# A change to a kernel

A Trainium2 kernel in raw Bass. Each change is traced through the code before it is run; then its result is given, and at the end why.

## The inputs

From the reference program:

~~~python
D_MODEL = 1024
BATCH = 1
SEQ = 256
DEPTH = 2
D_MIX = D_MODEL
MLA_HEADS = 8
NOPE_DIM = 64
ROPE_DIM = 32
V_DIM = 64
QK_DIM = NOPE_DIM + ROPE_DIM
Q_RANK = 256
KV_RANK = 128
MLA_WIDTH = MLA_HEADS * V_DIM
LRU_WIDTH = D_MIX - MLA_WIDTH
LRU_BLOCKS = 8
LRU_BLOCK = LRU_WIDTH // LRU_BLOCKS
CONV_WIDTH = 4
LRU_C = 8.0
IN_SPLITS = (Q_RANK, Q_RANK + KV_RANK, Q_RANK + KV_RANK + ROPE_DIM,
             Q_RANK + KV_RANK + ROPE_DIM + LRU_WIDTH)
IN_COLS = Q_RANK + KV_RANK + ROPE_DIM + 2 * LRU_WIDTH
D_FF = 2816
N_EXPERTS = 8
TOP_K = 2
D_FF_EXPERT = 3584
N_DENSE = (DEPTH + 1) // 2
N_MOE = DEPTH // 2
ROPE_THETA = 10000.0
Q_BLOCK = 128
EPS = 1e-6
kernel_name = "hymba_mla_rglru_moe_adaln_trunk"
~~~

The reference program's inputs, by name, type and shape:

~~~text
x: float32 [1, 256, 1024]
c: float32 [1, 1024]
positions: int32 [1, 256]
w_ada: float32 [2, 2, 1024, 3072]
b_ada: float32 [2, 2, 3072]
norm_gain: float32 [2, 2, 1024]
w_in: float32 [2, 1024, 1440]
latent_gain: float32 [2, 384]
w_q_up: float32 [2, 256, 768]
w_kv_up: float32 [2, 128, 1024]
q_gain: float32 [2, 96]
k_gain: float32 [2, 96]
conv_w: float32 [2, 4, 512]
conv_b: float32 [2, 512]
w_a: float32 [2, 8, 64, 64]
b_a: float32 [2, 512]
w_x: float32 [2, 8, 64, 64]
b_x: float32 [2, 512]
lru_lambda: float32 [2, 512]
out_gain: float32 [2, 1024]
w_out: float32 [2, 1024, 1024]
ffn_w_gate: float32 [1, 1024, 2816]
ffn_w_up: float32 [1, 1024, 2816]
ffn_w_down: float32 [1, 2816, 1024]
router_w: float32 [1, 1024, 8]
moe_w_gate: float32 [1, 8, 1024, 3584]
moe_w_up: float32 [1, 8, 1024, 3584]
moe_w_down: float32 [1, 8, 3584, 1024]
~~~

## The kernel

This version passes the check below. Parts that the changes do not touch are left out, as marked.

~~~python
from contextlib import ExitStack
import numpy as np
import concourse.bass as bass
from concourse import mybir
from concourse.alu_op_type import AluOpType as ALU
F32 = mybir.dt.float32
F32R = mybir.dt.float32r
I32 = mybir.dt.int32
U32 = mybir.dt.uint32
ACT = mybir.ActivationFunctionType
AX = mybir.AxisListType.X
P = 128
# ... lines 13 to 15 left out
GELU_B = float(np.sqrt(2.0 / np.pi))
# ... lines 17 to 21 left out
def cody_waite():
    c1 = 6.28125
    c2 = float(np.round((TWO_PI - c1) * 2.0 ** 21) / 2.0 ** 21)
    return c1, c2, float(np.float32(TWO_PI - c1 - c2))
def trunk(nc, x_in, c_in, pos_in, w_ada, b_ada, norm_gain, w_in, latent_gain, w_q_up, w_kv_up, q_gain, k_gain,
          conv_w, conv_b, w_a, b_a, w_x, b_x, lru_lambda, out_gain, w_out, ffn_gate, ffn_up, ffn_down,
          router_w, moe_gate, moe_up, moe_down, out):
    _, SEQ, D = x_in.shape
# ... lines 30 to 43 left out
    NE = router_w.shape[2]
    D_FFE = moe_gate.shape[3]
    LAT = Q_RANK + KV_RANK + ROPE
    NT = SEQ // P
    KD = D // P
# ... lines 49 to 53 left out
    SCALE = float(QK) ** -0.5
    assert NT == 2 and KD == 8 and LT == 4 and H == 8 and V == 64 and D_FF % FW == 0 and D_FFE % EW == 0
    assert DEPTH == 2 and Q_RANK == 256 and KV_RANK == 128
    inv_freq = [float(np.float32(1e4) ** np.float32(-2 * i / ROPE)) for i in range(HALF)]
    with ExitStack() as ctx:
        def sb(name, cols, dt=F32):
            return ctx.enter_context(nc.sbuf_tensor(name, [P, cols], dt))
        def two_views(name, cols):
            with nc.sbuf_tensor(f"{name}_r", [P, cols], F32R) as rounded:
                pass
            return sb(name, cols), rounded
        sems = {}
        def sem(name):
            if name not in sems:
                sems[name] = ctx.enter_context(nc.semaphore(name))
            return sems[name]
        ps = ctx.enter_context(nc.psum_tensor("ps", [P, 8, 512], F32))
        PIECE = KD * EW
        HALFP = PIECE // 2
        arena = sb("arena", SLOTS * PIECE)
        CELL = 3 * D
# ... lines 75 to 77 left out
        x = sb("x", NT * D)[:, :].rearrange("p (t d) -> p t d", t=NT)
        hT, hTr = (v[:, :].rearrange("p (k n) -> p k n", k=KD) for v in two_views("hT", KD * SEQ))
        F, Fr = two_views("F", 3724)
        ident = sb("ident", P)
        identr = ctx.enter_context(nc.sbuf_tensor("identr", [P, P], F32R))
        gainc = sb("gainc", 6)
        nm2 = sb("nm2", 2 * LT)
        ones = sb("ones", P)
        zero = sb("zero", 2)
        iota = sb("iota", SEQ + 1)
        colA = sb("colA", 126)
        colB = sb("colB", 96)
        adav = sb("adav", 4 * 24)[:, :].rearrange("p (a n) -> p a n", a=4)
        adaA = sb("adaA", 4 * KD)[:, :].rearrange("p (a n) -> p a n", a=4)
        cact = sb("cact", KD)
        hb = sb("hb", 16)
        m2ls = sb("m2ls", 2 * LT)
        st = sb("st", 48)
        rs = sb("rs", 48)
        mx = sb("mx", 2 * H)
        den = sb("den", 2 * H)
        mark = sb("mark", 16)
        posm = sb("posm", NT * NE)[:, :].rearrange("p (t e) -> p t e", t=NT)
# ... lines 101 to 106 stand in the diff
        wl = splitr[:, SPLITS * HALFP:].rearrange("p (s n) -> p s n", s=SPLITS)
        tokens, tokensr = two_views("tokens", 3 * D)
        def part(buf, at, *dims):
            n = int(np.prod(dims))
            v = buf[:, at:at + n]
            if len(dims) == 1:
                return v
            names = "abcd"[:len(dims)]
            return v.rearrange(f"p ({' '.join(names)}) -> p {' '.join(names)}",
                               **{k: d for k, d in zip(names[1:], dims[1:])})
        xn = part(F, 0, NT, D)
        gr = part(F, 0, LT, SEQ)
        cT = part(F, 1024, 3, SEQ)
        xp = part(F, 1792, LT, SEQ + TAPS - 1)
        maskr = part(Fr, 2828, P)
        mask = part(F, 2956, P)
        gains = part(F, 3084, 4, ROPE)
        rt = part(F, 3212, 2, NT, 2, ROPE)
        cs = part(F, 3468, NT, 2, HALF)
        rw = part(F, 3532, KD, NE)
        tri = part(F, 3596, P)
# ... lines 128 to 141 left out
        osb = part(F, 1792, NT, H, V)
        yx = part(F, 1792, 2, 512)
# ... lines 144 to 154 left out
        f_tg = part(F, 0, FT * SEQ)
        f_hid = part(F, FT * SEQ, FT * SEQ)
        hh = part(tokensr, 0, KD, SEQ)
        hl = hTr
        fh = part(tokensr, KD * SEQ, 2, FT * SEQ)
        fl = part(Fr, 2 * FT * SEQ, 2, FT * SEQ)
        hTh = part(tokensr, 0, KD, P)
        hTl = part(tokensr, KD * P, KD, P)
        fTs = part(tokensr, 2 * KD * P, 2, EFT * P)
        hnat = part(F, 0, NT, D)
        e_tg = part(F, 2048, EW)
        e_hid = part(F, 2560, EW)
        fTs_last = part(Fr, 2048, 2, EFT * P)
# ... lines 168 to 175 stand in the diff
        rowbuf = part(work, 12800, 512)
        cpad = part(work, 17728, KD, 63)
        pick = part(work, 18232, 8)
        gacc = lq.rearrange("p i n -> p (i n)")
        ynat = hT[:, 0:KD // 2, :].rearrange("p k n -> p (k n)")
        moe_gate_acc = part(tokens, 2 * D, D)
        moe_gate_bias = tokens[0:1, 0:D]
        gate_row = hT[:, KD // 2:KD, :].rearrange("p k n -> p (k n)")
        pos_i = sb("pos_i", NT, I32)
        pos_f = sb("pos_f", NT)
# ... lines 186 to 190 left out
        def place(cell, cols):
            if cell < CELLS:
                return arena[:, cell * CELL:cell * CELL + cols]
            if cell < TOKENS:
                return split[:, (cell - SPLIT0) * CELL:(cell - SPLIT0) * CELL + cols]
            return tokens[:, 0:cols]
# ... lines 197 to 211 left out
        GATE = (((0, 1, 1, 2 * D), (1, 1, 2, 2 * D), (2, 1, TOKENS, 2 * D), (3, 3, 5, 0), (6, 2, 6, 0)),
# ... lines 213 to 258 left out
        for kind, a, i, cell, _ in fills:
# ... lines 260 to 262 left out
        for kind, a, i, cell, _ in late:
# ... lines 264 to 292 left out
        COUNT = 2 * TABLE
# ... lines 294 to 302 left out
        def bank2(b, n=2):
            return ps[:, b:b + n, :].rearrange("p b n -> p (b n)")
# ... lines 305 to 314 left out
        def _(sp):
            sp.dma_start(x[:, :, :], x_in[0].rearrange("(t p) d -> p t d", p=P)).then_inc(sem("x_in"), 16)
            def piece(i, e):
# ... lines 318 to 320 left out
                if kind == "d":
                    src = moe_down[0, es, c * EW:(c + 1) * EW, :].rearrange("e (f p) n -> p (e f) n", p=P)
                    dst = part(arena, at, EFT, D)
# ... lines 324 to 328 left out
            for n, (kind, a, i, cell, waits) in enumerate(fills):
# ... lines 330 to 336 left out
                if kind == "ffn":
                    f = slice(i * FW, (i + 1) * FW)
                    for u, src, dims in (("g", ffn_gate[0][:, f].rearrange("(k p) f -> p k f", p=P), (KD, FW)),
                                         ("u", ffn_up[0][:, f].rearrange("(k p) f -> p k f", p=P), (KD, FW)),
                                         ("d", ffn_down[0][f, :].rearrange("(f p) n -> p f n", p=P), (FT, D))):
# ... lines 342 to 350 left out
                elif kind == "bias":
                    sp.dma_start(gate_home(a), b_ada[a // 2, a % 2, 2 * D:].unsqueeze(0).broadcast_to([P, D]))\
# ... lines 353 to 357 left out
                elif kind == "wout":
                    n = min(3, KD - 3 * i)
                    sp.dma_start(part(place(cell, n * D), 0, n, D),
                                 w_out[a, i * 3 * P:(i * 3 + n) * P, :].rearrange("(k p) n -> p k n", p=P))\
                        .then_inc(s, 16)
                else:
                    sp.dma_start(wq, w_q_up[a].rearrange("(k p) n -> p k n", p=P)).then_inc(s, 16)
                    sp.dma_start(wkv, w_kv_up[a]).then_inc(s, 16)
                    for g, w in enumerate((w_a, w_x)):
                        pair = w[a].rearrange("(i two) r c -> two r i c", two=2)
                        for two in range(2):
                            r = slice(64 * two, 64 * two + 64)
# ... lines 370 to 377 left out
            sp.wait_ge(sem("meta"), 1)
            passes = sp.value_load(meta[0:1, COUNT:COUNT + 1], min_val=NE, max_val=2 * NE)
            AHEAD = (SPLITS + 1) // 2
            rest(1, sp.value_load(meta[0:1, 1:2], min_val=0, max_val=NE - 1), 0, AHEAD)
            with sp.Fori(1, passes) as p:
                e, e_next = (sp.value_load(meta[0:1, bass.ds(q, 1)], min_val=0, max_val=NE - 1) for q in (p, p + 1))
# ... lines 384 to 390 left out
        def _(pool):
# ... lines 392 to 410 left out
            for l in range(DEPTH):
# ... lines 412 to 417 left out
                    pool.wait_ge(sem("setup"), 2)
                g.memset(wbd[:, 0, :, :], 0.0).then_inc(sem("pad"), 1)
                g.memset(wbd[:, 1, :, :], 0.0).then_inc(sem("pad"), 1)
                g.memset(xp[:, :, 0:TAPS - 1], 0.0).then_inc(sem("pad"), 1)
                pool.wait_ge(sem("pad"), 3 * (l + 1))
                g.memset(mark[:, 0:1], 0.0).then_inc(sem("wbd_zero"), 1)
                if l == 0:
                    for kind, a, k, cell, waits in late:
                        for name, value in waits:
                            pool.wait_ge(sem(name), value)
                        if kind == "gate":
                            dst, src = gate_piece(a, k)
                            g.dma_start(dst, src).then_inc(sem("late_gate_in"), 16)
                            continue
                        if kind == "bias":
                            g.dma_start(ffn_gate_bias, b_ada[0, 1, 2 * D:].unsqueeze(0))\
                                .then_inc(sem("late_bias_in"), 16)
                            continue
                        g.dma_start(place(cell, 3 * D), w_ada[a // 2, a % 2, k * P:(k + 1) * P, :])\
                            .then_inc(late_sem(cell), 16)
            pool.wait_ge(sem("ada_red"), 4)
            g.dma_start(moe_gate_bias, b_ada[1, 1, 2 * D:].unsqueeze(0)).then_inc(sem("late_bias_in"), 16)
            pool.wait_ge(sem("hnat_ps"), 2)
            g.memset(swT, 0.0).then_inc(sem("no_outputs"), 1)
            g.memset(ynat, 0.0).then_inc(sem("no_outputs"), 1)
            g.iota(w_row[:, :, 1:2], pattern=[[P, NT], [1, 1]], base=0, channel_multiplier=1,
                   allow_small_or_imprecise_dtypes=True).then_inc(sem("no_outputs"), 1)
            pool.wait_ge(sem("no_outputs"), 3)
            g.memset(mark[:, 3:4], 0.0).then_inc(sem("y_sb"), 1)
            pool.wait_ge(sem("hnat"), 2)
            g.dma_start(h_rows.rearrange("(t p) d -> p t d", p=P), hnat).then_inc(sem("late_bias_in"), 16)
            pool.wait_ge(sem("meta"), 1)
# ... lines 450 to 459 stand in the diff
            tr = nc.tensor.transpose
            def ada_rows(k):
                w = place(wait_fill(pe, "ada", 0, k), 2 * D)
                for r in range(4):
                    last = mm(ps[32 * r:32 * r + 32, 7, :], cpad[:, k, 31 - r:63 - r], w[:, 512 * r:512 * r + 512],
                              start=k == 0, stop=k == KD - 1, skip_group_check=True)
                last.then_inc(sem("ada_row"), 1)
            def row_columns(rows, bank):
                for i in range(4):
                    last = mm(ps[:, bank, 8 * i:8 * i + 8], rows[:, i * P:(i + 1) * P], pick, start=True, stop=True)
                return last
            def ada_columns(acc, js, bank, last_step):
                pe.wait_ge(sem("ada_step"), last_step)
                for j in js:
                    last = mm(ps[:, bank, j:j + 96], acc[:, j * P:(j + 1) * P], ones[:, 0:96],
# ... lines 475 to 488 left out
            def gate_row_sums(acc, bank):
                for half in range(2):
                    last = mm(ps[:, bank + half, :], ones[:, :], acc[:, 512 * half:512 * half + 512], start=True, stop=True)
# ... lines 492 to 504 left out
            def mixer(l):
# ... lines 506 to 516 left out
                else:
                    tile_transposes(2, 0)
                    pe.wait_ge(sem("x_new"), 2 * NT)
                    gate_row_sums(place(0, CELL)[:, 2 * D:], 6)
# ... lines 521 to 526 left out
                def latents(t, k):
                    return mm(ps[:, 4 + t, 0:LAT], hT[:, k, t * P:(t + 1) * P], win(k, 0, LAT),
                              start=(k == 0), stop=(k == KD - 1), skip_group_check=True)
                def recurrent(which, k):
                    b0 = (6, 0)[which]
                    for i in range(LT):
                        c0 = LAT + which * LRU + i * P
                        last = mm(ps[:, b0 + i // 2, (i % 2) * SEQ:(i % 2 + 1) * SEQ], win(k, c0, c0 + P),
# ... lines 535 to 622 left out
                pe.wait_ge(sem("xr"), l + 1)
# ... lines 624 to 663 left out
                parts = [part(place(wait_fill(pe, "wout", l, i), 3 * D), 0, 3, D) for i in range(3)]
# ... lines 665 to 689 left out
            def dense():
                norm_transposes(1, lambda: ada_reduce(place(TOKENS, 3 * D), 2 * KD, 0, step["ada", 1, KD - 1]))
                def triple(out_, w, xh, xl, first, last_):
                    h, lo = (s[:, w[0], w[1]:w[1] + P] for s in (wh, wl))
                    mm(out_, h, xh, start=first, stop=False, skip_group_check=True)
                    mm(out_, h, xl, start=False, stop=False, skip_group_check=True)
                    return mm(out_, lo, xh, start=False, stop=last_, skip_group_check=True)
                def down_triple(out_, xh, xl, at, first, last_):
                    b, c0 = at
                    h, lo = wh[:, b, c0:c0 + 512], wl[:, b, c0:c0 + 512]
                    mm(out_, xh, h, start=first, stop=False, skip_group_check=True)
                    mm(out_, xh, lo, start=False, stop=False, skip_group_check=True)
                    return mm(out_, xl, h, start=False, stop=last_, skip_group_check=True)
                for n, (kind, c) in enumerate(units):
                    if n == len(units) - 1:
# ... lines 705 to 707 left out
                        ada_reduce(place(0, 3 * D), 2 * KD, 0, step["ada", 2, KD - 1])
                    pe.wait_ge(sem("f_lo"), n + 1)
                    if kind == "d":
                        pe.wait_ge(sem("fl"), c + 1)
                        for t in range(NT):
                            for half in range(2):
                                for f in range(FT):
                                    fs = slice(f * SEQ + t * P, f * SEQ + (t + 1) * P)
                                    last = down_triple(ps[:, 4 + 2 * t + half, :], fh[:, c % 2, fs], fl[:, c % 2, fs],
                                                       (n % SPLITS, f * D + half * 512), c == 0 and f == 0,
# ... lines 718 to 731 left out
            def experts():
                def logits(t):
                    for k in range(KD):
                        last = mm(ps[:, 2 + t, 0:NE], hT[:, k, t * P:(t + 1) * P], rw[:, k, :],
# ... lines 736 to 738 left out
                for i in range(SPLITS):
                    mm(ps[:, 0, 0:1], ident[:, :], zero[:, 0:1], start=True, stop=True).then_inc(sem("w_used"), 1)
# ... lines 741 to 752 left out
                    last.then_inc(sem("hnat_ps"), 1)
                pe.wait_ge(sem("chosen"), 1)
                both = rs[:, 0:NT * NE]
                first = rs[:, 0:NE].unsqueeze(1).broadcast_to([P, 2, NE])
                mm(ps[:, 2, 0:2 * NE], tri, both, start=True, stop=False, skip_group_check=True)
                mm(ps[:, 2, NE:3 * NE].rearrange("p (a e) -> p a e", a=2), ones[:, :], first, start=False, stop=False,
                   skip_group_check=True)
                mm(ps[:, 2, 2 * NE:3 * NE], ones[:, :], rs[:, NE:2 * NE], start=False, stop=True, skip_group_check=True)\
# ... lines 761 to 763 left out
                pe.wait_ge(sem("meta"), 1)
                weights(0)
                pe.wait_ge(sem("gate_row"), 2)
                passes = pe.value_load(meta[0:1, COUNT:COUNT + 1], min_val=NE, max_val=2 * NE)
                with pe.Fori(0, passes) as p:
                    one_pass(p)
                last_spread(passes)
            def gather(p):
                pe.wait_ge(sem("sel"), p + 1)
                for k in range(KD):
                    for t in range(NT):
                        last = mm(ps[:, 2 + k // 4, (k % 4) * P:(k % 4 + 1) * P], hnat[:, t, k * P:(k + 1) * P],
# ... lines 776 to 778 left out
            def slot_rows(p):
                pe.wait_ge(sem("sel"), p + 1)
                for t in range(NT):
                    last = mm(ps[:, 7, 0:1], sel[:, t, :], w_row[:, t, 1:2], start=(t == 0), stop=(t == NT - 1))
# ... lines 783 to 789 left out
            def weights(p):
                for t in range(NT):
                    tr(ps[:, 7, t * P:(t + 1) * P], sel[:, t, :], ident[:, :])
                for t in range(NT):
# ... lines 794 to 809 stand in the diff
                for t in range(NT):
                    for half in range(2):
                        mm(ps[:, 2 - 2 * t + half, :], swT[:, t * P:(t + 1) * P],
                           ynat[:, half * 512:(half + 1) * 512], start=True, stop=True)\
                            .then_inc(sem("last_ps"), 1)
            def one_pass(p):
                def triple(out_, xh, xl, at, n, first, last_):
                    b, c0 = at
                    h, lo = wh[:, b, c0:c0 + n], wl[:, b, c0:c0 + n]
                    mm(out_, xh, h, start=first, stop=False, skip_group_check=True)
                    mm(out_, xh, lo, start=False, stop=False, skip_group_check=True)
                    return mm(out_, xl, h, start=False, stop=last_, skip_group_check=True)
                for j in range(HP):
                    kind, c = pieces[j // 2]
# ... lines 824 to 834 stand in the diff
                        for f in range(EFT // 2):
                            ff = half * EFT // 2 + f
                            for n in range(2):
                                last = triple(ps[:, 4 + n, :], *(x_[:, ff * P:(ff + 1) * P] for x_ in fT_parts(c)),
                                              (j % SPLITS, f * D + n * 512), 512, c == 0 and ff == 0,
                                              c == ECHUNKS - 1 and ff == EFT - 1)
                    else:
                        for k in range(KD // 2):
                            kk = half * KD // 2 + k
# ... lines 844 to 851 stand in the diff
                        turn_rows(p + 1)
                    if j in turn_after:
                        c = turn_after[j]
                        pe.wait_ge(sem("e_hid"), p * ECHUNKS + c + 1)
                        if c == 1:
                            pe.wait_ge(sem("swT"), p + 1)
# ... lines 858 to 877 left out
        def _(act):
# ... lines 879 to 893 left out
            for l in range(DEPTH):
                for i, v in enumerate((q_gain, k_gain)):
                    act.dma_start(gains[:, 2 * l + i, :], v[l:l + 1, NOPE:QK].broadcast_to([P, ROPE]))\
# ... lines 897 to 906 left out
            A(identr[:, :], ident[:, :], ACT.Copy).then_inc(sem("a_set"), 1)
            A(maskr, mask, ACT.Copy).then_inc(sem("a_set"), 1)
# ... lines 909 to 920 left out
            def norm(n, meanwhile=None):
# ... lines 922 to 928 left out
                if n == 0:
                    act.wait_ge(sem("ada_row"), KD)
                    A(rowbuf, ps[:, 7, :], ACT.Copy).then_inc(sem("row_sb"), 1)
# ... lines 932 to 944 left out
            def mixer(l):
                norm(2 * l)
                for t in range(NT):
                    act.wait_ge(sem("cn"), 2 * l + t + 1)
                    for i, (a, b) in enumerate(((0, Q_RANK), (Q_RANK, RAW), (RAW, LAT))):
                        last = A(sq[:, t, a:b], cn[:, t, a:b], ACT.Square, scale=float((b - a) ** -0.5),
# ... lines 951 to 955 left out
                A(xp[:, :, TAPS - 1:], bank2(6).rearrange("p (i n) -> p i n", i=LT), ACT.Copy).then_inc(sem("xp"), 1)
# ... lines 957 to 962 left out
                A(gr, bank2(0).rearrange("p (i n) -> p i n", i=LT), ACT.Copy).then_inc(sem("rec_sb"), 1)
                act.wait_ge(sem("rec_sb"), l + 1)
                A(lq, gr, ACT.Square).then_inc(sem("g_sq"), 1)
                def squares(t):
                    bq, bk = ((4, 2), (6, 0))[t]
                    n = 2 * l + t
                    kv = bank2(bk).rearrange("p (h n) -> p h n", h=H)
# ... lines 970 to 976 left out
                    A(v_sb[:, t, :].rearrange("p (h n) -> p h n", h=H), kv[:, :, NOPE:NOPE + V], ACT.Copy,
                      scale=rs[:, 33 + 3 * t:34 + 3 * t]).then_inc(sem("v"), 1)
                def turned_q(t, bq):
                    act.wait_ge(sem("qkT_ps"), 4 * l + 2 * t + 1)
                    A(qT[0:QK, :, t * P:(t + 1) * P], ps[0:QK, bq:bq + 2, :].rearrange("p b (h n) -> p (b h) n", h=4),
                      ACT.Copy, scale=gainc[0:QK, 4 + l:5 + l]).then_inc(sem("qT"), 1)
# ... lines 983 to 987 left out
                A(kT[0:QK, :, 0:P], ps[0:QK, 2:4, :].rearrange("p b (h n) -> p (b h) n", h=4), ACT.Copy)\
# ... lines 989 to 997 left out
                def exps(n, buf, b0, keys, at, heads):
                    act.wait_ge(sem("nmax"), 3 * l + n + 1)
                    per = 512 // keys
                    for h in heads:
                        src = ps[:, b0 + (h - heads[0]) // per, (h % per) * keys:(h % per + 1) * keys]
# ... lines 1003 to 1010 left out
                A(PT[:, 1, 4:8, :].rearrange("p h n -> p (h n)"), ps[:, 0, :], ACT.Copy).then_inc(sem("pT_a"), 1)
                act.wait_ge(sem("rg"), 2 * l + 1)
                for i in range(LT):
                    m = slice(l * LT + i, l * LT + i + 1)
                    last = A(lr[:, i, :], la[:, i, :], ACT.Exp, bias=nm2[:, m], scale=nm2[:, m])
                last.then_inc(sem("lt"), 1)
                for i in range(LT):
                    m = slice(l * LT + i, l * LT + i + 1)
# ... lines 1019 to 1023 left out
                for i in range(2):
                    last = A(mT[:, i, :], ps[:, 0, i * SEQ:(i + 1) * SEQ], ACT.Copy,
# ... lines 1026 to 1036 left out
                for i in range(LT):
                    last = A(mT[:, LT + i, :], lx[:, i, :], ACT.Copy,
# ... lines 1039 to 1042 left out
                if l == 1:
                    act.wait_ge(sem("piece0_in"), 16)
                    act.wait_ge(sem("wout_done"), 12)
                    A(wh[:, 0, :], piece_half(0), ACT.Copy).then_inc(sem("w_hi"), 1)
            def dense():
                def high(n):
                    kind, c = units[n]
                    act.wait_ge(sem(f"ffn_{kind}{c % 3}_in"), 16 * (c // 3 + 1))
                    if n >= SPLITS:
                        act.wait_ge(sem("f_wused"), n - SPLITS + 1)
                    A(wh[:, n % SPLITS, :], unit(kind, c), ACT.Copy).then_inc(sem("f_hi"), 1)
                norm(1, lambda: high(0))
                for half, ready in enumerate(("hT_act", "hT_dve")):
                    act.wait_ge(sem(ready), 2)
                    A(hh[:, 4 * half:4 * half + 4, :], hT[:, 4 * half:4 * half + 4, :], ACT.Copy)\
                        .then_inc(sem("hh"), 1)
                high(1)
                high(2)
                for n, (kind, c) in enumerate(units):
                    if kind == "u":
# ... lines 1063 to 1065 left out
                        A(fh[:, c % 2, :], f_hid, ACT.Copy).then_inc(sem("fh"), 1)
# ... lines 1067 to 1069 left out
                A(gacc, bank2(2), ACT.Copy).then_inc(sem("gate_row"), 1)
            def experts():
                norm(3)
                high(0, 1)
                for t in range(NT):
                    act.wait_ge(sem("hnat_ps"), t + 1)
                    A(hnat[:, t, :], bank2(4 + 2 * t), ACT.Copy).then_inc(sem("hnat"), 1)
                act.wait_ge(sem("grow_ps"), 4)
                A(gate_row, bank2(0), ACT.Copy).then_inc(sem("gate_row"), 1)
# ... lines 1079 to 1082 left out
                act.wait_ge(sem("meta"), 1)
                passes = act.value_load(meta[0:1, COUNT:COUNT + 1], min_val=NE, max_val=2 * NE)
                with act.Fori(0, passes) as p:
                    one_pass(p)
            def high(p, j):
# ... lines 1088 to 1091 left out
                A(wh[:, j % SPLITS, :], piece_half(j), ACT.Copy).then_inc(sem("w_hi"), 1)
            def high_h(p):
                for half in range(2):
                    act.wait_ge(sem("gath_ps"), 2 * p + half + 1)
                    A(hTh[:, half * 4:half * 4 + 4, :].rearrange("p k n -> p (k n)"), ps[:, 2 + half, :], ACT.Copy)\
# ... lines 1097 to 1107 stand in the diff
                    if j in silu_after:
                        c = silu_after[j]
                        act.wait_ge(sem("w_used"), p * HP + j + 1 + SPLITS)
                        A(e_tg, ps[:, 2 * (c % 2), :], ACT.Tanh, scale=0.5).then_inc(sem("e_tanh"), 1)
                    if j in turn_after:
                        act.wait_ge(sem("fT_ps"), p * ECHUNKS + turn_after[j] + 1)
                        A(fT_parts(turn_after[j])[0], ps[:, 6 + turn_after[j] % 2, :], ACT.Copy)\
# ... lines 1115 to 1125 left out
        def _(dve):
            v = nc.vector
            chain = [0]
            def link(ins):
                chain[0] += 1
                ins.then_inc(sem("dve"), 1)
                dve.wait_ge(sem("dve"), chain[0])
            roots = [0]
            def steps(kind, a, ks):
                for k in ks:
# ... lines 1136 to 1139 left out
                    else:
# ... lines 1141 to 1145 left out
                        w = place(cell, CELL)[:, at + (k - k0) * D:at + (k - k0 + 1) * D]
# ... lines 1147 to 1160 left out
            def normalise(n, t):
                dve.wait_ge(sem("ss_n"), 2 * n + t + 1)
                rstd(1, 1.0 / D, t)
# ... lines 1164 to 1181 left out
            v.tensor_reduce(pick, ident.rearrange("p (g r) -> p r g", g=4)[:, 0:8, :], AX, ALU.add)\
# ... lines 1183 to 1236 left out
            def gate_broadcast(a, bank):
                dve.wait_ge(sem("grow_ps"), a + 1)
                dve.wait_ge(sem("bias_in"), 16 * (a // 2 + 1))
                v.tensor_tensor(gate_home(a), bank2(bank), gate_home(a), ALU.add).then_inc(sem("gate_ok"), 1)
# ... lines 1241 to 1263 left out
            def down_update(t, half):
# ... lines 1265 to 1268 left out
                cols = slice(512 * half, 512 * half + 512)
# ... lines 1270 to 1275 left out
            def bc(col, n):
                return col.unsqueeze(2).broadcast_to([P, col.shape[1], n])
# ... lines 1278 to 1292 left out
            def mixer(l):
# ... lines 1294 to 1328 left out
                def taps(ws):
                    for w in ws:
# ... lines 1331 to 1336 left out
                        else:
                            last.then_inc(sem("xr"), 1)
# ... lines 1339 to 1384 left out
                v.tensor_copy(PT[:, 0, :, :].rearrange("p h n -> p (h n)"), bank2(4)).then_inc(sem("pT_d"), 1)
# ... lines 1386 to 1395 left out
                def heads_out(t):
                    dve.wait_ge(sem("o_ps"), 2 * l + t + 1)
                    v.tensor_tensor(osb[:, t, :, :], ps[:, 6 + t, :].rearrange("p (h n) -> p h n", h=H),
                                    bc(den[:, (1 - t) * H:(2 - t) * H], V), ALU.mult).then_inc(sem("o_sb"), 1)
# ... lines 1400 to 1427 left out
                def update(t, half, n, scale):
                    bank = (4 + 2 * t + half, 2 * t + half)[n]
                    cols = slice(512 * half, 512 * half + 512)
# ... lines 1431 to 1466 left out
            def dense():
                def low(n):
                    dve.wait_ge(sem("f_hi"), n + 1)
                    v.tensor_tensor(wl[:, n % SPLITS, :], unit(*units[n]), wh[:, n % SPLITS, :].bitcast(F32),
                                    ALU.subtract).then_inc(sem("f_lo"), 1)
                norm(1, lambda: low(0))
                dve.wait_ge(sem("hT_dve"), 2)
                for half in range(2):
                    hs = slice(4 * half, 4 * half + 4)
                    dve.wait_ge(sem("hh"), half + 1)
                    v.tensor_tensor(hl[:, hs, :], hT[:, hs, :], hh[:, hs, :].bitcast(F32), ALU.subtract)\
# ... lines 1478 to 1480 left out
                for n, (kind, c) in enumerate(units):
                    if kind == "u":
# ... lines 1483 to 1489 left out
                        v.tensor_tensor(fl[:, c % 2, :], f_hid, fh[:, c % 2, :].bitcast(F32), ALU.subtract)\
# ... lines 1491 to 1511 left out
            def experts():
                evacuate_tile(3, 1)
                top = part(F, 2560, NT, 8)
                idx = part(F, 2576, NT, 8).bitcast(U32)
                idf = part(F, 2592, NT, 2)
                one = part(F, 2600, NT, 2, 8)
                for t in range(NT):
                    dve.wait_ge(sem("lg_ps"), t + 1)
                    lg = st[:, 16 + 8 * t:24 + 8 * t]
                    link(v.tensor_copy(lg, ps[:, 2 + t, 0:NE]))
# ... lines 1522 to 1524 left out
                link(v.tensor_tensor(one.rearrange("p t r e -> p (t r) e"),
                                     iota[:, 0:NE].unsqueeze(1).broadcast_to([P, 2 * NT, NE]),
                                     idf.rearrange("p t r -> p (t r)").unsqueeze(2).broadcast_to([P, 2 * NT, NE]),
                                     ALU.is_equal))
                chosen = rs[:, 0:NT * NE]
                v.tensor_tensor(chosen.rearrange("p (t e) -> p t e", t=NT), one[:, :, 0, :], one[:, :, 1, :],
                                ALU.add).then_inc(sem("chosen"), 1)
                v.tensor_tensor(st[:, 8:10].unsqueeze(2), top[:, :, 1:2], top[:, :, 0:1], ALU.subtract)\
# ... lines 1533 to 1535 left out
                link(v.scalar_tensor_tensor(out=posm.rearrange("p t e -> p (t e)"), in0=ps[:, 2, 0:NT * NE], scalar=1.0,
                                            in1=chosen, op0=ALU.add, op1=ALU.mult))
                per = part(F, 2724, NE)
                inc = part(F, 2716, NE)
                v.tensor_scalar(per, ps[:, 2, 2 * NE:3 * NE], float(P), 1.0, ALU.is_gt, ALU.add)
                for t in range(NT):
                    last = v.tensor_scalar(sel[:, t, :], iota[:, 1:P + 1], posm[:, t, 0:1], None, ALU.is_equal)
                last.then_inc(sem("sel"), 1)
                dve.wait_ge(sem("sel"), 1)
                link(v.tensor_tensor_scan(inc, ones[:, 0:NE], per, 0.0, ALU.mult, ALU.add))
                link(v.tensor_copy(meta[:, COUNT:], inc[:, NE - 1:NE]))
                started = part(F, 2732, TABLE, NE)
                starts = part(F, 2872, TABLE, NE)
                pass_of = iota[:, 0:TABLE].unsqueeze(2).broadcast_to([P, TABLE, NE])
                ends = inc.unsqueeze(1).broadcast_to([P, TABLE, NE])
                link(v.tensor_tensor(started, ends, pass_of, ALU.is_le))
                link(v.tensor_tensor(starts, started, ends, ALU.mult))
                expert_of = part(F, 3012, TABLE)
                first_of = part(F, 3032, TABLE)
                link(v.tensor_reduce(expert_of, started, AX, ALU.add))
                link(v.tensor_reduce(first_of, starts, AX, ALU.max))
                link(v.tensor_scalar(expert_of, expert_of, float(NE - 1), None, ALU.min))
                link(v.tensor_tensor(first_of, iota[:, 0:TABLE], first_of, ALU.subtract))
                link(v.tensor_scalar(first_of, first_of, 1.0, None, ALU.min))
                link(v.tensor_copy(meta[:, 0:TABLE], expert_of))
                link(v.tensor_copy(meta[:, TABLE:COUNT], first_of))
# ... lines 1562 to 1579 stand in the diff
                        v.tensor_tensor(x[:, t, cols], x[:, t, cols], ps[:, 2 - 2 * t + half, :], ALU.add)\
                            .then_inc(sem("x_final"), 1)
            def low(p, j):
                dve.wait_ge(sem("w_hi"), p * HP + j + 1)
                v.tensor_tensor(wl[:, j % SPLITS, :], piece_half(j), wh[:, j % SPLITS, :].bitcast(F32),
                                ALU.subtract).then_inc(sem("w_lo"), 1)
            def low_h(p):
                for half in range(2):
                    dve.wait_ge(sem("hT_hi"), 2 * p + half + 1)
                    v.tensor_tensor(hTl[:, half * 4:half * 4 + 4, :].rearrange("p k n -> p (k n)"),
                                    ps[:, 2 + half, :],
                                    hTh[:, half * 4:half * 4 + 4, :].rearrange("p k n -> p (k n)").bitcast(F32),
                                    ALU.subtract).then_inc(sem("hT_lo"), 1)
            def select(p):
                e = dve.value_load(meta[0:1, bass.ds(p, 1)], min_val=0, max_val=NE - 1)
                second = dve.value_load(meta[0:1, bass.ds(p + TABLE, 1)], min_val=0, max_val=1)
                slots = iota[:, bass.ds(second * P + 1, P)]
# ... lines 1597 to 1612 stand in the diff
                    if j in silu_after:
                        c = silu_after[j]
                        dve.wait_ge(sem("e_tanh"), p * ECHUNKS + c + 1)
# ... lines 1616 to 1621 left out
                    if j in turn_after:
                        c = turn_after[j]
                        dve.wait_ge(sem("fT_hi"), p * ECHUNKS + c + 1)
                        high, low_ = fT_parts(c)
                        v.tensor_tensor(low_, ps[:, 6 + c % 2, :], high.bitcast(F32), ALU.subtract)\
                            .then_inc(sem("fT_lo"), 1)
                    if j == ROWS_AFTER + 2:
                        dve.wait_ge(sem("row_ps"), p + 1)
                        v.tensor_copy(slot_row[:, 0:1], ps[:, 7, 0:1]).then_inc(sem("slot_row"), 1)
                    if j == SPLIT_H_AFTER:
                        low_h(p + 1)
# ... lines 1633 to 1638 stand in the diff
            for l in range(DEPTH):
                mixer(l)
                if l == 0:
                    dense()
# ... lines 1643 to 1647 left out
def kernel(**inputs):
# ... lines 1649 to 1652 left out
    for name in _INS:
        a = np.ascontiguousarray(inputs[name])
        arrays[f"in_{name}"] = a
        args.append(nc.dram_tensor(f"in_{name}", a.shape, mybir.dt.from_np(a.dtype), kind="ExternalInput").ap())
    shape = arrays["in_x"].shape
    args.append(nc.dram_tensor("out_x", shape, F32, kind="ExternalOutput").ap())
# ... lines 1659 to 1661 left out
~~~

## The check

Each version is built for the chip and then run in the instruction-level simulator with its race detector on. The run must end, and the outputs must be finite and agree with the reference within bounds. A version can fail by a data race, a semaphore race, a deadlock, NaN or inf, wrong values, a read of memory that it has not written, or a refusal by the build. The simulator fills memory that was never written with NaN and refuses most reads of bytes that still belong to an earlier tile.

## Change 1, to the kernel above

~~~diff
--- before.py
+++ after.py
@@ -101,6 +101,8 @@
         wts = sb("wts", NT * NE)[:, :].rearrange("p (t e) -> p t e", t=NT)
         meta = sb("meta", 2 * (2 * NE + 1) + 1, I32)
         slot_row = sb("slot_row", 1, U32)
+        out_row = sb("out_row", 2 * NT, U32)
+        y_rows = nc.dram_tensor("y_rows", (2 * NE, P, D), F32, kind="Internal").ap()
         h_rows = nc.dram_tensor("h_rows", (SEQ, D), F32, kind="Internal").ap()
         split, splitr = two_views("split", 2 * SPLITS * HALFP)
         wh = splitr[:, 0:SPLITS * HALFP].rearrange("p (s n) -> p s n", s=SPLITS)
@@ -168,8 +170,6 @@
         sel = part(F, 3072, NT, P)
         swTr = part(Fr, 3328, NT * P)
         swT = swTr.bitcast(F32)
-        yh = part(tokensr, 2 * KD * P, D)
-        yl = part(Fr, 2048, D)
         w_row = rs[:, 32:36].rearrange("p (t c) -> p t c", t=NT)
         w_slot = rs[:, 36:37]
         hrow = part(F, 0, D)
@@ -450,10 +450,24 @@
             pool.wait_ge(sem("late_bias_in"), 48)
             passes = pool.value_load(meta[0:1, COUNT:COUNT + 1], min_val=NE, max_val=2 * NE)
             with pool.Fori(0, passes) as p:
+                pool.wait_ge(sem("y_sb"), p + 1)
+                pool.value_load(meta[0:1, bass.ds(p, 1)], min_val=0, max_val=NE - 1)
+                g.dma_start(y_rows[bass.ds(p, 1)].rearrange("o p d -> p (o d)"), ynat).then_inc(sem("y_out"), 16)
                 pool.wait_ge(sem("slot_row"), p + 1)
                 pool.value_load(meta[0:1, bass.ds(p, 1)], min_val=0, max_val=NE - 1)
                 g.indirect_dma_start(hrow, None, h_rows, bass.IndirectOffsetOnAxis(ap=slot_row[:, 0:1], axis=0))\
                     .then_inc(sem("hrow"), 16)
+            flat = y_rows.rearrange("o p d -> (o p) d")
+            pool.wait_ge(sem("out_row"), 1)
+            pool.wait_ge(sem("y_out"), 16 * passes)
+            pool.value_load(meta[0:1, 0:1], min_val=0, max_val=NE - 1)
+            for r in range(2):
+                for t in range(NT):
+                    if r:
+                        pool.wait_ge(sem("x_add"), 16 * NT)
+                    g.indirect_dma_start(x[:, t, :], None, flat,
+                                         bass.IndirectOffsetOnAxis(ap=out_row[:, 2 * t + r:2 * t + r + 1], axis=0),
+                                         compute_op=ALU.add).then_inc(sem("x_add"), 16)
         @block.tensor
         def _(pe):
             mm = nc.tensor.matmul
@@ -794,16 +808,6 @@
                     last = mm(ps[:, 7, NT * P:NT * P + 1], sel[:, t, :], w_row[:, t, 0:1], start=(t == 0),
                               stop=(t == NT - 1))
                 last.then_inc(sem("swT_ps"), 1)
-            def spread(p):
-                pe.wait_ge(sem("yl"), p + 1)
-                pe.wait_ge(sem("hT_lo"), 2 * p + 2)
-                for t in range(NT):
-                    rows = swTr[:, t * P:(t + 1) * P]
-                    for half in range(2):
-                        cols = slice(half * 512, (half + 1) * 512)
-                        mm(ps[:, 2 + 2 * t + half, :], rows, yh[:, cols], start=True, stop=False)
-                        last = mm(ps[:, 2 + 2 * t + half, :], rows, yl[:, cols], start=False, stop=True)
-                    last.then_inc(sem("spread_ps"), 1)
             def last_spread(p):
                 pe.wait_ge(sem("y_sb"), p + 1)
                 pe.wait_ge(sem("hT_lo"), 2 * p + 2)
@@ -824,11 +828,9 @@
                     half = j % 2
                     if kind == "g" and c == 0:
                         pe.wait_ge(sem("hT_lo"), 2 * p + half + 1)
-                    if kind == "g" and c == 1 and half == 0:
-                        pe.wait_ge(sem("x_add"), 2 * p + 1)
                     if kind == "d" and half == 0:
                         if c == 0:
-                            pe.wait_ge(sem("x_add"), 2 * p + 2)
+                            pe.wait_ge(sem("y_sb"), p + 1)
                         pe.wait_ge(sem("fT_lo"), p * ECHUNKS + c + 1)
                     pe.wait_ge(sem("w_lo"), p * HP + j + 1)
                     if kind == "d":
@@ -844,8 +846,6 @@
                             last = triple(ps[:, 2 * (c % 2) + (kind == "u"), :], hTh[:, kk, :], hTl[:, kk, :],
                                           (j % SPLITS, k * EW), EW, kk == 0, kk == KD - 1)
                     last.then_inc(sem("w_used"), 1)
-                    if j == 2:
-                        spread(p)
                     if j == ROWS_AFTER:
                         slot_rows(p + 1)
                     if j == GATHER_AFTER:
@@ -1097,11 +1097,7 @@
                         .then_inc(sem("hT_hi"), 1)
             def one_pass(p):
                 for j in range(HP):
-                    if j == 0:
-                        act.wait_ge(sem("y_sb"), p + 1)
-                        A(yh, ynat, ACT.Copy).then_inc(sem("yh"), 1)
                     if j == 3:
-                        act.wait_ge(sem("spread_ps"), 2 * p + 2)
                         act.wait_ge(sem("swT_ps"), p + 1)
                         A(swTr, ps[:, 7, 0:NT * P], ACT.Copy)
                         A(w_slot, ps[:, 7, NT * P:NT * P + 1], ACT.Copy).then_inc(sem("swT"), 1)
@@ -1562,18 +1558,38 @@
                 dve.wait_ge(sem("w_exp"), 1)
                 link(v.tensor_scalar(st[:, 10:12], st[:, 8:10], 0.5, 0.5, ALU.mult, ALU.add))
                 link(v.tensor_scalar(st[:, 8:10], st[:, 8:10], -0.5, 0.5, ALU.mult, ALU.add))
+                shares = part(F, 2732, NT, 2, NE)
                 for r, w in ((0, st[:, 8:10]), (1, st[:, 10:12])):
-                    last = v.tensor_tensor(one[:, :, r, :], one[:, :, r, :], bc(w, NE), ALU.mult)
+                    last = v.tensor_tensor(shares[:, :, r, :], one[:, :, r, :], bc(w, NE), ALU.mult)
                 link(last)
-                link(v.tensor_tensor(wts, one[:, :, 0, :], one[:, :, 1, :], ALU.add))
+                link(v.tensor_tensor(wts, shares[:, :, 0, :], shares[:, :, 1, :], ALU.add))
                 v.tensor_copy(w_row[:, :, 0:1], wts[:, :, 0:1]).then_inc(sem("meta"), 1)
                 low_h(0)
                 low(0, 1)
                 low(0, 2)
+                first_slot = part(F, 2764, NE)
+                slot_of = part(F, 2772, NT, NE)
+                of_both = part(F, 2788, NT, 2, NE)
+                slot = part(F, 2820, NT, 2)
+                kept = part(F, 2824, NT, 2)
+                most = part(F, 2828, 1)
+                link(v.tensor_tensor(first_slot, inc, per, ALU.subtract))
+                link(v.scalar_tensor_tensor(out=slot_of, in0=first_slot.unsqueeze(1).broadcast_to([P, NT, NE]),
+                                            scalar=float(P), in1=posm, op0=ALU.mult, op1=ALU.add))
+                for r in range(2):
+                    last = v.tensor_tensor(of_both[:, :, r, :], one[:, :, r, :], slot_of, ALU.mult)
+                link(last)
+                link(v.tensor_reduce(slot.rearrange("p t r -> p (t r)"), of_both.rearrange("p t r e -> p (t r) e"), AX,
+                                     ALU.add))
+                link(v.tensor_scalar(most, inc[:, NE - 1:NE], float(P), -float(P), ALU.mult, ALU.add))
+                link(v.tensor_scalar(kept, slot, most, None, ALU.is_le))
+                link(v.scalar_tensor_tensor(out=slot, in0=slot, scalar=float(P - 1), in1=kept, op0=ALU.add, op1=ALU.mult))
+                v.tensor_copy(out_row[:, :], slot.rearrange("p t r -> p (t r)")).then_inc(sem("out_row"), 1)
                 passes = dve.value_load(meta[0:1, COUNT:COUNT + 1], min_val=NE, max_val=2 * NE)
                 with dve.Fori(0, passes) as p:
                     one_pass(p)
                 for t in range(NT):
+                    dve.wait_ge(sem("x_add"), 16 * 2 * NT)
                     for half in range(2):
                         dve.wait_ge(sem("last_ps"), 2 * t + half + 1)
                         cols = slice(512 * half, 512 * half + 512)
@@ -1597,16 +1613,8 @@
                 for t in range(NT):
                     v.tensor_scalar(sel[:, t, :], slots, posm[:, t, bass.ds(e, 1)], None, ALU.is_equal)
                 v.tensor_copy(w_row[:, :, 0:1], wts[:, :, bass.ds(e, 1)]).then_inc(sem("sel"), 1)
-            def add(p, t):
-                dve.wait_ge(sem("spread_ps"), 2 * p + t + 1)
-                v.tensor_tensor(x[:, t, :], x[:, t, :], bank2(2 + 2 * t), ALU.add).then_inc(sem("x_add"), 1)
             def one_pass(p):
                 for j in range(HP):
-                    if j == 0:
-                        dve.wait_ge(sem("yh"), p + 1)
-                        v.tensor_tensor(yl, ynat, yh.bitcast(F32), ALU.subtract).then_inc(sem("yl"), 1)
-                    if j in (2, 3):
-                        add(p, j - 2)
                     if j == 10:
                         dve.wait_ge(sem("swT_ps"), p + 1)
                         select(p + 1)
@@ -1633,6 +1641,7 @@
                     if j == HP - 1:
                         dve.wait_ge(sem("w_used"), (p + 1) * HP + SPLITS)
                         dve.wait_ge(sem("swT"), p + 1)
+                        dve.wait_ge(sem("y_out"), 16 * (p + 1))
                         v.scalar_tensor_tensor(out=ynat, in0=bank2(4), scalar=w_slot, in1=gate_row, op0=ALU.mult,
                                                op1=ALU.mult).then_inc(sem("y_sb"), 1)
                     low(p, j + SPLITS)
~~~

### Trace

1. The hunks, in order.
 - Allocation: adds `out_row` (4 U32 columns) and a DRAM tensor `y_rows` (16 blocks of 128 rows).
 - Views: drops `yh` and `yl`.
 - Pool: each trip stores `ynat` to `y_rows[p]` (`y_out`); after the loop, four indirect gathers with add go into `x` (`x_add`).
 - PE: `spread` goes, with its waits on `yl` and `hT_lo`. The two `x_add` waits become one `y_sb` wait at the first "d" piece.
 - ACT: drops the `y_sb` wait, the `yh` copy and the `spread_ps` wait before the `swTr` write.
 - DVE set-up: `shares` replaces the in-place scaling of `one`; row indices are computed into `out_row`; the tail waits for `x_add` at 64.
 - DVE pass: `add` and `yl` go; a `y_out` wait precedes the `ynat` write.

2. Which pass does `y_rows[p]` hold? Pool's first `y_sb` increment follows the zeroing of `ynat`, so `y_rows[0]` is zeros. The DVE write at `j == HP - 1` of pass p brings `y_sb` to p+2, so `y_rows[p+1]` holds pass p. The last pass is never stored and goes through `last_spread`, as before.

3. Are the indices right? `first_slot = inc - per` is the expert's first pass, and `posm` counts from 1. For an expert starting at pass 3 with posm 5, slot is 389 and the row is 389+127 = 516 = 4*128+4, which is block 4, slot 4. `most` is 128*(passes-1). A slot in the last pass exceeds it, gets kept = 0 and reads row 0, which is zeros. The highest row is 128*passes-1, at most 2047, and every such block is stored. Both values and bounds close.

4. Does the scratch survive? TABLE is 17, because `meta` has 2*17+1 columns. `started` spans F 2732..2868, and its last readers ran under `link`. The new views lie at 2732..2829. `inc` (2716..2724), `per` (2724..2732) and `one` (2600..2632) are untouched, and `one` now stays 0/1 as `of_both` needs. The region is inside `e_hid` and the second half of `fTs_last`, which only this DVE rewrites, later and behind its `e_tanh` wait. No overlap bites.

5. Is `ynat` overwritten while its store reads it? At the end of pass p, DVE waits for `y_out` at 16*(p+1). Pool's store p waits for `y_sb` at p+1. For p=0 this is 16 after 1; for p=7 it is 128 after 8. Store p+1 cannot issue until DVE has passed that wait, so no later increment can fill the count. Pool then waits for `slot_row` at p+1, produced earlier in the same pass. No cycle appears.

6. Do the accumulating DMAs collide? The two r=0 DMAs target different tiles. Both r=1 DMAs follow `x_add` reaching 32, and DVE waits for 64 before its final adds. The Trainium skill's DMA page says accumulation must be issued from GpSimd and that overlapping accumulates must be separated by a completion semaphore; both hold. It does not spell out a gather with add. The `y_out` wait at 16*passes covers the DRAM reads.

7. PSUM after the removed waits. Banks 4 and 5 are rewritten by "d" in pass p after `y_sb` reaches p+1, which follows DVE's read of `bank2(4)` in pass p-1. Banks 2 and 3, written by "g" and "u" of the second chunk, were last read by `low_h`, and `hT_lo` is waited for at both halves of the first "g" chunk. The spread's use of those banks is gone, so its release is not needed.

8. `w_slot` in later passes: ACT at j=3 of pass p+1 overwrites what DVE read for `ynat` of pass p. DVE issues `low(p, HP-1+SPLITS)` after that read. With SPLITS = 3 this supplies `w_lo` (p+1)*HP+3, which PE needs at j=2. ACT's refill of that split slot would wait for that `w_used`. The body of `high` and its call are left out, but the counts fit. This suspicion does not rest on `spread_ps` alone.

9. `swTr` in pass 0: which wait orders ACT's first write after Pool's zeroing? Pool runs `g.memset(swT, 0.0).then_inc(sem("no_outputs"), 1)` after `hnat_ps` reaches 2, waits for `no_outputs` at 3, then raises `y_sb`. Columns 3328..3584 of F are the same bytes as `swTr`. Formerly ACT ran `act.wait_ge(sem("y_sb"), p + 1)` at j=0, so its j=3 `A(swTr, ps[:, 7, 0:NT * P], ACT.Copy)` followed the memset. That line is deleted.

10. Remaining waits on ACT's path: `swT_ps` at 1. It comes from `weights(0)`, behind PE's `meta` wait at 1, which DVE raises. DVE's chain to `meta` uses `lg_ps`, `chosen`, PE counts and `w_exp`, none from Pool after the memset. `hnat` is ACT's own. `late_bias_in` at 32 would cover only a DMA issued before the memset; the 48 wait is Pool's own.

11. Could PE bring the order in? Its `y_sb` wait is now under `kind == "d" and half == 0` with c == 0. A "d" piece needs g and u of chunk 0 finished, which are j=0..3. ACT at j=3 depends on PE work no later than j=2 by the counts of step 8, so this wait cannot precede it. The old PE route, `yl` from `yh` from `y_sb`, went with `spread`. Lines 1079 to 1082 of ACT and some PE lines are left out; nothing printed makes them wait for Pool here.

12. Same question for Pool's iota into `w_row[:, :, 1:2]`, read by `slot_rows(1)`: that call waits for `sel` at 2, from DVE at j=10 or later, and the first "d" probably precedes it. It looks covered by the `y_sb` wait. The `ynat` zeroing is covered by `y_out` at 16.

13. Weighing. Indices, store hand-off, accumulation and PSUM reuse hold. What is left is the pair of writes to `swT`: Pool's memset and ACT's first copy, whose only printed order was the deleted `y_sb` wait. In time the memset would very likely land first, so values would be right, but a detector that wants an ordering edge would report two unordered writes. A race is forecast, with the hidden lines as the main doubt.

Verdict before the run: it fails with a data race (chance of passing: 33 in 100).

### Result

The version failed with a data race.

~~~text
RaceCondition: Single-core race (core 0)
WRITE(F_r) without proper synchronization with prior op WRITE(F_r) which is Pool instruction #54, but this WRITE is only synchronized with Pool instructions through #52.
Prior Instruction I-489 :  PL Memset wait:S[hnat_ps]>=2 out=[dt.float32@F_r_set+3328:[[3724, 128], [1, 256]]] mode=Const constant=0  update:S[no_outputs]++1
Current Instruction I-4066 : ACT Activation wait:S[swT_ps]>=R[Activation_tmp_4063] out=[dt.float32r@F_r_set+3328:[[3724, 128], [1, 256]]] in=[dt.float32@ps_set+3584:[[4096, 128], [1, 256]], 0, 1, 0] func=ActivationFunctionType.Copy 
  Fil
~~~

## Trying a fix

Step 9 found this fault. Prior write I-489, Pool instruction #54, is the memset of `swT`; current write I-4066 is ACT's copy into `swTr` at F_r+3328. ACT is ordered only through Pool #52. Its deleted `y_sb` wait must return before that copy.

~~~diff
--- before.py
+++ after.py
@@ -1099,4 +1099,5 @@
                 for j in range(HP):
                     if j == 3:
+                        act.wait_ge(sem("y_sb"), p + 1)
                         act.wait_ge(sem("swT_ps"), p + 1)
                         A(swTr, ps[:, 7, 0:NT * P], ACT.Copy)
~~~

Pool raises `y_sb` after `no_outputs` reaches 3, so the wait orders the memset before ACT's copy. In later passes it also orders DVE's read of `w_slot` before ACT rewrites it. DVE's next `y_sb` increment waits for `swT` at p+1, so it follows this wait, and no cycle appears. The remaining risk is a hidden fault in the gathers with add, in their final values, or in the order of the `w_row` iota. Chance of passing: 85 in 100.

The patched version passed the check.

The run confirms that the restored wait closes the reported pair, and the check found no second fault; nothing was run on a chip. The patch cures the fault. It restores one wait that change 1 removed, and gives up ACT's freedom to copy before `y_sb`. "must return before that copy" is too strong: the printed reader left, `last_spread`, runs after ACT's copies, so dropping `g.memset(swT, 0.0)` and its count would also remove the pair.

## Why change 1 failed

Two engines that write the same bytes need an ordering edge, whatever their likely timing. The rule comes from the message; the Trainium skill's architecture page likewise calls unsynchronised access by independent engines a real hazard. Before the change, ACT's `y_sb` wait at j = 0 protected the copy at j = 3. The `swT_ps` wait is a PE increment that does not imply the memset. A late memset could zero only rows that no printed line reads. `last_spread` reads the last pass's copy, at least seven passes later, and PE's `y_sb` wait at the first "d" piece of pass 0 puts the memset before that copy. So the race is real, but the printed lines show no wrong value from it.

The trace in hindsight. Step 9 decided it: it named the memset, the ACT copy, the 256 shared columns and the deleted wait. The message confirms the first three, and the diff shows the fourth. Step 11 leaned on the hidden order of `pieces` and on ACT's hidden refill waits, and step 10 on left-out ACT lines; the message settles that doubt. Step 12's "probably precedes it" about the iota into `w_row` was a guess; the patched version keeps that iota and PE's `y_sb` wait, and the check reported nothing, though ACT's added wait may supply that order too. Step 8's `w_slot` order rests on the left-out body of `high`. The failure does not settle it, and in the patched version the `y_sb` wait supplies that order directly.

To carry over. When a change deletes a stage together with its waits, list every earlier access that those waits ordered before a later access to the same bytes, where at least one of the two is a write, or, in PSUM, before another engine's access to the same bank and quadrant, reads included, on the waiting engine or on one that waits for it. Include set-up memsets whose only reader has just been removed. Each pair that nothing else orders needs another chain of waits or an explicit drain, or one of its accesses must go or move to other bytes, or, for two engines in PSUM, to another bank or quadrant.
